# A change to a kernel

A Trainium2 kernel in raw Bass. Each change is traced through the code before it is run; then its result is given, and at the end why.

## The inputs

From the reference program:

~~~python
D_MODEL = 1024
BATCH = 1
SEQ = 512
DEPTH = 2
N_MIXERS = 2
EPS = 1e-6
A_EXPAND = 2
A_WIDTH = A_EXPAND * D_MODEL
A_CHUNK = 128
A_HEADS = 16
A_HEAD_DIM = A_WIDTH // A_HEADS
B_GROUPS = ((128, 1), (512, 4), (2048, 16))
B_N_GROUPS = len(B_GROUPS)
B_HEADS = 16
B_HEAD_DIM = 64
B_WIDTH = B_HEADS * B_HEAD_DIM
B_QKV = B_N_GROUPS * 3 * B_WIDTH
B_TOTAL_HEADS = B_N_GROUPS * B_HEADS
REL_BUCKETS = 32
REL_EXACT = 8
REL_MAX_DISTANCE = 1024
N_A_LAYERS = (DEPTH + 1) // 2
N_B_LAYERS = DEPTH // 2
NEG_INF = -1e30
N_MEM = 256
N_A_LAYERS_2 = DEPTH // 2
N_B_LAYERS_2 = DEPTH - N_A_LAYERS_2
QBLOCK = 128
TOK_HEADS = 12
HEAD_DIM = 64
MEM_HEADS = 4
MEM_HEAD_DIM = 64
TOK_WIDTH = TOK_HEADS * HEAD_DIM
MEM_WIDTH = MEM_HEADS * MEM_HEAD_DIM
MIX_WIDTH = TOK_WIDTH + MEM_WIDTH
MLA_Q_RANK = 256
MLA_KV_RANK = 128
MLA_NOPE = 64
MLA_ROPE = 32
MLA_V = HEAD_DIM
ROPE_THETA = 10000.0
MLA_IN = MLA_Q_RANK + MLA_KV_RANK + MLA_ROPE + MEM_WIDTH
NSA_GROUPS = 2
NSA_BRANCHES = 3
def setup_inputs(seed=0):
    out = dict(first_inputs(seed))
    for name, value in second_inputs(seed + 1).items():
        if name != "x":
            out[name + "_2"] = value
    return out
def setup_inputs(seed=0):
    import zlib
    import numpy as np
    out = dict(_drawn_inputs(seed))
    spreads = {}
    factors = {'mla_q_norm_g_2': 8.0,
     'mla_kv_norm_g_2': 8.0,
     'cmp_pos_2': 5.051,
     'cmp_b1_2': 28.338,
     'mem_2': 2.824,
     'w_mem_kv_2': 2.788}
    for name, (base, spread) in spreads.items():
        noise = np.random.default_rng([zlib.crc32(name.encode()), seed]).standard_normal(out[name].shape)
        drawn = base * np.exp(spread * noise) if base else spread * noise
        out[name] = __import__('jax').numpy.asarray(drawn.astype(out[name].dtype))
    for name, factor in factors.items():
        out[name] = (out[name] * factor).astype(out[name].dtype)
    return out
~~~

## The kernel

This version passes the check below. Parts that the changes do not touch are left out, as marked.

~~~python
import math
from contextlib import ExitStack
import numpy as np
import concourse.bass as bass
from concourse import mybir
F32 = mybir.dt.float32
F32R = mybir.dt.float32r
ALU = mybir.AluOpType
ACT = mybir.ActivationFunctionType
AX = mybir.AxisListType
P = 128
SEQ, D = 512, 1024
TT = SEQ // P
KD = D // P
# ... lines 15 to 22 left out
N_MEM = 256
HEADS = 12
MLA_QR, MLA_KVR, MLA_NOPE, MLA_ROPE = 256, 128, 64, 32
# ... lines 26 to 45 left out
class Counts:
    def __init__(self, known):
        self.known, self.total, self.value = known, {}, {}
    def step(self, name, *labels, by=1):
        self.total[name] = self.total.get(name, 0) + by
        for label in labels or (None,):
            self.value[name, label] = self.total[name]
        return by
# ... lines 54 to 60 stand in the diff
    cmp_pt_copied cmp_scored cmp_shifted cmp_weighted dve_step exp_done
    g_read gains_loaded gate_read group_diffs group_exps group_weights
    h1_zeroed half_ready head_turned heads_turned hidden_high hidden_split
    hot_loaded ident_loaded kv_copied kv_kept kvf_read masked
    maxed mem_high mem_kv_back mem_kv_copied mem_kv_stored mem_loaded
    mem_split mem_turned mix_const0 mix_ready mix_split ngates_read
    nq_read nsa_const o0_permuted o1_weighted o_read p_turned
# ... lines 68 to 78 left out
    panels, ids = [], {}
# ... lines 80 to 95 left out
    for part, c in (("u", 0), ("u", 1), ("g", 0), ("g", 1), ("u", 2), ("g", 2), ("u", 3), ("g", 3)):
# ... lines 97 to 100 left out
        for hf in range(2):
# ... lines 102 to 144 left out
        for kk in range(2):
# ... lines 146 to 154 left out
def build(nc, A, out, scratch, ctx, counts):
    step, at = counts.step, counts.at
    sem = {name: ctx.enter_context(nc.semaphore(name)) for name in SIGNALS.split()}
    panels, ids, widths = weight_panels(A)
    base = [(nc.sbuf_base + 63) // 64 * 64]
    def at_off(name, shape, off, dt=F32):
        return nc.alloc_sbuf_tensor_at(name, shape, dt, offset=off)
    def place(nbytes):
        base[0] += nbytes
        return base[0] - nbytes
    KB = 1024
    ident = at_off("ident", [P, P], place(512))
# ... lines 167 to 169 left out
    XTH = at_off("xt_high", [P, KD, SEQ], xt0, F32R)
    XTL = at_off("xt_low", [P, KD, SEQ], xt0 + 16 * KB, F32R)
    gb0 = place(8 * KB)
    GB = [at_off(f"gain{i}", [P, D], gb0 + 4 * KB * i) for i in range(2)]
    r0 = place(8 * KB)
    R = [at_off(f"row{i}", [P, D], r0 + 4 * KB * i) for i in range(2)]
    G = at_off("gate_rows", [P, 4, 512], r0)
    raw0 = place(16 * KB)
    RAW = [at_off(f"raw{i}", [P, 2048], raw0 + 8 * KB * i) for i in range(2)]
    w0 = place(32 * KB)
    WH = [at_off(f"w_high{i}", [P, 2048], w0 + 8 * KB * i, F32R) for i in range(2)]
    WL = [at_off(f"w_low{i}", [P, 2048], w0 + 16 * KB + 8 * KB * i, F32R) for i in range(2)]
# ... lines 182 to 187 stand in the diff
    HTL = at_off("hidden_low", [P, KF, SEQ], rg + 44 * KB, F32R)
    ps = [ctx.enter_context(nc.psum_tensor(f"bank{i}", [P, 512], F32)) for i in range(8)]
# ... lines 190 to 197 left out
    BS = at_off("b_s_all", [P, 2048], r0)
    MTH = at_off("mem_high", [P, KD, N_MEM], rg + 32 * KB, F32R)
    MTL = at_off("mem_low", [P, KD, N_MEM], rg + 40 * KB, F32R)
    KVS = at_off("mem_kv_out", [P, 2, 4, N_MEM], rg + 48 * KB)
    MEM = at_off("mem_rows", [P, 2, D], rg + 56 * KB)
# ... lines 203 to 215 stand in the diff
    bS = at_off("b_norm", [P, TT, 16], rg + 80 * KB + 2304)
# ... lines 217 to 224 stand in the diff
    ZR = at_off("mla_c", [P, TT, 416], r0)
# ... lines 226 to 285 left out
    SS = small[:, 0:16]
# ... lines 287 to 299 left out
    def task(scores, view, scale, bias, heads, turns, values, finish, width):
        return dict(scores=scores, view=view, scale=scale, bias=bias, heads=heads, turns=turns,
                    values=values, finish=finish, width=width)
    def heads_of(rows, t, h0, n):
        return rows[:, t, :].rearrange("p (h d) -> p h d", d=64)[:, h0:h0 + 2 * n - 1:2, :]
    def keys_reversed(w, h0, n, lo, hi):
# ... lines 306 to 311 stand in the diff
                for j in range(4):
                    sc, hd, tn, va = [], [], [], []
                    for e in range(2):
                        h = 4 * (j // 2) + 2 * e + j % 2
                        s = 64 * (j % 2)
                        sc.append((e * 256 + lo, e * 256 + hi, bQT[s:s + 64, h // 2, P * b:P * b + P],
# ... lines 318 to 347 left out
    def row_task(out, q, k, scale, bias, W, v, pair, o, t, gate=None, first=True, last=True):
        n = len(out)
        s = n % 8
        tk = task([(0, W, q, k)], lambda t, W=W: t[:, 0:W], scale, bias,
                  [(0, W, NM[:, s:s + 1], DS[:, s:s + 1])],
                  [(P * w, P) for w in range(W // P)],
                  [v(w) for w in range(W // P)], gate, (NM[:, s:s + 1], 1, 0))
        tk.update(bank=6 + pair % 2, rows=slice(o, o + 64), cols=slice(P * t, P * t + P), first=first, last=last,
                  pair=pair, opens=o == 0 and t == 0 and first, closes=o == 64 and t == TT - 1 and last)
# ... lines 357 to 365 left out
    def mla_tasks():
        out = []
        for j in range(HEADS // 2):
            for t in range(TT):
                for h in (2 * j, 2 * j + 1):
                    W = P * (t + 1)
# ... lines 372 to 375 left out
    def nsa_tasks():
        out = []
        for i in range(HEADS // 2):
            for t in range(TT):
                for br in range(2):
                    for g in range(2):
                        W = P * (t + 1)
# ... lines 383 to 387 left out
    ATT = {}
    for g in range(3):
        for hf in range(2):
# ... lines 391 to 398 left out
        sp.dma_start(ident[:], A["ident"]).then_inc(sem["ident_loaded"], step("ident_loaded", by=16))
# ... lines 400 to 407 left out
                sp.wait_ge(sem["w_low_ready"], at("w_low_ready", g - 2))
# ... lines 409 to 420 left out
    def _(pe):
        def mm3(o, lh, ll, rh, rl, start, stop):
            pe.matmul(o, lh, rh, start=start, stop=False, skip_group_check=True)
            pe.matmul(o, lh, rl, start=False, stop=False, skip_group_check=True)
            return pe.matmul(o, ll, rh, start=False, stop=stop, skip_group_check=True)
        def early_half(name, jobs, s, panel_done=True):
            g = ids[name][0]
            pe.wait_ge(sem["w_low_ready"], at("w_low_ready", g))
# ... lines 429 to 439 left out
                ins.then_inc(sem["product_done"], step("product_done", ("panel", g)))
        def product(name, nk, jobs, free, after_rows=None, between=None):
            gs = ids[name]
            for i, g in enumerate(gs):
                if between and i == 1:
                    between()
                if after_rows and i == 0:
                    early_half(name, jobs, after_rows)
                    continue
                pe.wait_ge(sem["w_low_ready"], at("w_low_ready", g))
                for j, (o, operands) in enumerate(jobs):
                    if i == 0:
                        free(j)
                    for kk in range(nk):
                        ins = mm3(o, *operands(kk, i * nk + kk, WH[g % 2], WL[g % 2]),
                                  i == 0 and kk == 0, i == len(gs) - 1 and kk == nk - 1)
                    last = i == len(gs) - 1
                    labels = ([("acc", name, j)] if last else []) + ([("panel", g)] if j == len(jobs) - 1 else [])
                    if labels:
                        ins.then_inc(sem["product_done"], step("product_done", *labels))
        def feature(w, c, xh, xl, n=SEQ):
            def operands(kk, k, wh, wl):
                a = kk * w + c
                return wh[:, a:a + P], wl[:, a:a + P], xh[:, k, 0:n], xl[:, k, 0:n]
            return operands
        def token(w, c, n, tokens, xh, xl):
            def operands(kk, k, wh, wl):
                a = kk * w + c
                return xh[:, k, tokens], xl[:, k, tokens], wh[:, a:a + n], wl[:, a:a + n]
            return operands
        def down(name, kt, hh, hl, ready, free, s):
# ... lines 471 to 480 left out
                pe.wait_ge(sem["w_low_ready"], at("w_low_ready", g))
# ... lines 482 to 485 left out
                ins.then_inc(sem["product_done"], step("product_done", ("panel", g)))
            for t in range(TT):
# ... lines 488 to 492 left out
                        pe.wait_ge(sem["w_low_ready"], at("w_low_ready", g))
# ... lines 494 to 496 left out
                labels = [("acc", name, t)]
                if t == TT - 1:
                    labels += [("panel", gs[-2]), ("panel", gs[-1])]
                ins.then_inc(sem["product_done"], step("product_done", *labels))
            for t in (TT - 2, TT - 1):
                turn_row(s, t)
        def turn_row(s, t):
# ... lines 504 to 508 left out
            for k in range(KD):
# ... lines 510 to 557 stand in the diff
            for u in range(N // 2 + 3):
                if u < N // 2:
                    a, b = 2 * u, 2 * u + 1
                    if u >= 2:
                        pe.wait_ge(sem["masked"], at("masked", (name, b - 4)))
                    for n in (a, b):
                        (lo, hi, q, k), = tasks[n]["scores"]
                        pe.matmul(ps[n % 4][:, lo:hi], q, k, start=True,
                                  stop=True).then_inc(sem["scored"], step("scored", (name, n)))
                if 2 <= u < N // 2 + 2:
                    for m in (2 * u - 4, 2 * u - 3):
                        pe.wait_ge(sem["p_scaled"], at("p_scaled", (name, m)))
                        if m >= 2:
                            pe.wait_ge(sem["pt_copied"], at("pt_copied", (name, m - 2)))
                        for i, (c, w) in enumerate(tasks[m]["turns"]):
                            ins = pe.transpose(ps[4 + m % 2][0:w, i * P:(i + 1) * P], SBs[m % 6][:, c:c + w], ident[:])
                        ins.then_inc(sem["p_turned"], step("p_turned", (name, m)))
                if u >= 3:
                    a, b = 2 * u - 6, 2 * u - 5
                    pe.wait_ge(sem["pt_copied"], at("pt_copied", (name, b)))
                    if tasks[a]["opens"] and tasks[a]["pair"] >= 2:
                        pe.wait_ge(sem["pair_split"], at("pair_split", (name, tasks[a]["pair"] - 2)))
                    parts = len(tasks[a]["values"])
                    for i in range(parts):
                        for m in (a, b):
                            tk = tasks[m]
                            ins = pe.matmul(ps[tk["bank"]][tk["rows"], tk["cols"]], tk["values"][i],
                                            PTs[m % 4][:, i * P:(i + 1) * P],
# ... lines 586 to 594 stand in the diff
                pe.wait_ge(sem["mix_ready"], at("mix_ready", (name, t)))
                for k in range(KD):
                    ins = pe.transpose(ps[2 * t + k // 4][:, (k % 4) * P:(k % 4 + 1) * P],
                                       src[:, t, k * P:(k + 1) * P], ident[:])
                ins.then_inc(sem["turned"], step("turned", (name, t)))
        def bias_rows():
# ... lines 601 to 606 left out
            ins.then_inc(sem["bias_multiplied"], step("bias_multiplied"))
# ... lines 608 to 632 left out
        setA, setB = (0, 1, 2, 3), (4, 5, 6, 7)
# ... lines 634 to 641 left out
                pe.wait_ge(sem["bias_copied"], at("bias_copied"))
# ... lines 643 to 668 left out
        for c in range(4):
            if c >= 2:
                product(("u", c), 4, [(ps[setB[j]][:], feature(512, j * P, XTH, XTL)) for j in range(4)],
                        lambda j, c=c: pe.wait_ge(sem["spatial_read"], at("spatial_read", 12 + j)) if c == 2 else pe.wait_ge(sem["u_read"], at("u_read", (c - 1, j))))
            product(("g", c), 4, [(ps[setA[j]][:], feature(512, j * P, XTH, XTL)) for j in range(4)],
                    lambda j, c=c: pe.wait_ge(sem["spatial_read"], at("spatial_read", 8 + j)) if c == 0 else pe.wait_ge(sem["g_read"], at("g_read", (c - 1, j))))
        def gmlp_free():
# ... lines 676 to 709 stand in the diff
            f = (l, i)
            for c in range(5):
                product(("gate", l, i, c), 4, [(ps[setA[j]][:], feature(512, j * P, XTH, XTL)) for j in range(4)],
# ... lines 713 to 720 left out
            def free():
                pe.wait_ge(sem["up_read"], at("up_read", (f, 5, 1)))
            down(("down", l, i), KF, HTH, HTL,
                 lambda k: pe.wait_ge(sem["hidden_split"], at("hidden_split", (f, k // 4))) if k % 4 == 0 else None, free, then)
# ... lines 725 to 744 left out
                    def operands(kk, k, wh, wl):
                        return (CTH[:, 2, tile(t)], CTL[:, 2, tile(t)], wh[:, n * 512:n * 512 + 512],
                                wl[:, n * 512:n * 512 + 512])
# ... lines 748 to 778 left out
                pe.wait_ge(sem["w_low_ready"], at("w_low_ready", g))
# ... lines 780 to 791 left out
                ins.then_inc(sem["product_done"], step("product_done", *labels))
# ... lines 793 to 858 left out
    def _(act):
        done = [0]
        def prepare(g):
            while done[0] <= min(g, len(panels) - 1):
                n = done[0]
                act.wait_ge(sem[f"panel_loaded{n % 2}"], at(f"panel_loaded{n % 2}", n))
                if n >= 2:
                    act.wait_ge(sem["product_done"], at("product_done", ("panel", n - 2)))
                w = widths[n]
                act.activation(WH[n % 2][:, 0:w], RAW[n % 2][:, 0:w], ACT.Copy).then_inc(sem["w_high_ready"], step("w_high_ready", n))
                done[0] += 1
        def after(name, j, labels_only=False):
            if j == 0:
                prepare(ids[name][-1] + 1)
            act.wait_ge(sem["product_done"], at("product_done", ("acc", name, j)))
        def split_turned(s, t, hh, perm=False):
            act.wait_ge(sem["turned"], at("turned", (s, t)))
            for b in range(2):
                dst = hh[:, 4 * b:4 * b + 4, t:SEQ:4] if perm else hh[:, 4 * b:4 * b + 4, t * P:(t + 1) * P]
                ins = act.activation(dst, ps[2 * t + b][:].rearrange("p (k n) -> p k n", k=4), ACT.Copy)
            ins.then_inc(sem["turned_high"], step("turned_high", (s, t)))
        def rows(s, y=None):
# ... lines 881 to 883 left out
            for t in range(TT + 1):
                if t < TT:
                    if kind in ("post", "post_pre"):
                        act.wait_ge(sem["product_done"], at("product_done", ("acc", y, t)))
# ... lines 888 to 891 left out
                        for half in range(2):
                            ins = act.activation(R[t % 2][:, 512 * half:512 * half + 512], ps[2 * t + half][:], ACT.Square,
                                                 accum_out=SS[:, 4 * t + half:4 * t + half + 1])
# ... lines 895 to 902 left out
                    if kind in ("pre", "post_pre"):
                        act.activation(R[t % 2][:], X[:, t, :], ACT.Square,
                                              accum_out=SS[:, 4 * t + 2:4 * t + 3]).then_inc(sem["squared_x"], step("squared_x", (s, t)))
                if y and t == TT - 1:
                    act.wait_ge(sem["product_done"], at("product_done", ("acc", y, t)))
                    prepare(ids[y][-1] + 1)
                if t >= 1 and s != "l12":
# ... lines 910 to 933 stand in the diff
            HH = MIX[name][0]
            for n in range(N + 8):
                if n < N:
                    act.wait_ge(sem["masked"], at("masked", (name, n)))
                    for a, b, m, d in tasks[n]["heads"]:
                        ins = act.activation(SBs[n % 6][:, a:b], SBs[n % 6][:, a:b], ACT.Exp, bias=m, scale=-1.0,
                                             accum_out=d)
                    ins.then_inc(sem["exp_done"], step("exp_done", (name, n)))
                if 4 <= n < N + 4:
                    m = n - 4
                    act.wait_ge(sem["p_turned"], at("p_turned", (name, m)))
                    if m >= 4:
                        act.wait_ge(sem["weighted"], at("weighted", (name, m - 4)))
                    w = P * len(tasks[m]["turns"])
                    act.activation(PTs[m % 4][:, 0:w], ps[4 + m % 2][:, 0:w], ACT.Copy).then_inc(sem["pt_copied"], step("pt_copied", (name, m)))
# ... lines 949 to 954 left out
                        act.wait_ge(sem["weighted"], at("weighted", (name, n - 8)))
# ... lines 956 to 984 left out
        def g_part(c):
# ... lines 986 to 992 left out
            for j in range(4):
                h = 4 * c + j
                act.wait_ge(sem["y_multiplied"], at("y_multiplied", h))
                act.activation(YH[:, h, :], U[:, c % 2, j, :], ACT.Copy).then_inc(sem["y_high_ready"], step("y_high_ready", h))
# ... lines 997 to 1005 left out
        rows("s1", "a_out")
        act.wait_ge(sem["xt_ready"], at("xt_ready", ("s1", TT - 1)))
        act.wait_ge(sem["rows_done"], at("rows_done", ("s1", TT - 1)))
        for src, dst, a in ((XTH, XWH, SEQ - 64), (XTH, XWH, 0), (XTL, XWL, SEQ - 64), (XTL, XWL, 0)):
# ... lines 1010 to 1037 stand in the diff
            f = (l, i)
            for c in range(6):
                gname = ("gate", l, i, c) if c < 5 else ("last", l, i)
                ng = 4 if c < 5 else 2
                for j in range(ng):
                    after(gname, j)
                    if c:
                        act.wait_ge(sem["hidden_split"], at("hidden_split", (f, c - 1)))
                    act.activation(G[:, j, :], ps[j][:], ACT.Silu).then_inc(sem["gate_read"], step("gate_read", (f, c, j)))
# ... lines 1047 to 1057 left out
        for t in range(TT):
# ... lines 1059 to 1062 left out
            act.activation(mPT[0][:, 0:256], ZR[:, t, 0:256], ACT.Square,
                                  accum_out=SS[:, t:t + 1]).then_inc(sem["c_read"], step("c_read", t))
# ... lines 1065 to 1102 left out
        ins = act.activation(VV[:, :, 0, :], ps[3][:].rearrange("p (t n) -> p t n", t=TT), ACT.Copy)
# ... lines 1104 to 1158 left out
    def _(dve):
        done = [0]
        chain = [0]
        def prepare(g):
            while done[0] <= min(g, len(panels) - 1):
                n = done[0]
                w = widths[n]
                dve.wait_ge(sem["w_high_ready"], at("w_high_ready", n))
                dve.tensor_tensor(WL[n % 2][:, 0:w], RAW[n % 2][:, 0:w], WH[n % 2][:, 0:w].bitcast(F32),
                                         ALU.subtract).then_inc(sem["w_low_ready"], step("w_low_ready", n))
                done[0] += 1
# ... lines 1170 to 1173 left out
        def after(name, j):
            if j == 0:
                prepare(ids[name][-1] + 1)
            dve.wait_ge(sem["product_done"], at("product_done", ("acc", name, j)))
# ... lines 1178 to 1184 left out
        def rows(s, y=None):
# ... lines 1186 to 1188 left out
            for t in range(TT + 1):
# ... lines 1190 to 1194 left out
                        dve.wait_ge(sem["product_done"], at("product_done", ("acc", y, t)))
# ... lines 1196 to 1227 left out
                                                        in1=GB[0 if kind == "pre" else 1][:], op0=ALU.mult, op1=ALU.mult).then_inc(sem["rows_done"], step("rows_done", (s, t)))
                if y and t == TT - 1:
# ... lines 1230 to 1264 stand in the diff
            HH, HL = MIX[name]
            for n in range(N + 9):
                if n < N:
                    tk = tasks[n]
                    m_ap = tk["width"][0]
                    sb, sc = tk["view"](SBs[n % 6]), tk["view"](ps[n % 4])
                    if name == "nsa" and n < 96 and n % 16 == 0:
                        i = n // 16
                        if i >= 2:
                            dve.wait_ge(sem["masked"], at("masked", (name, 16 * (i - 1) - 1)))
# ... lines 1275 to 1280 left out
                        dve.wait_ge(sem["p_turned"], at("p_turned", (name, n - 6)))
                    dve.wait_ge(sem["scored"], at("scored", (name, n)))
                    if tk["bias"] is not None:
                        ins = dve.tensor_tensor_reduce(sb, sc, tk["bias"], -tk["scale"], BIG, ALU.add, ALU.min, m_ap)
                    else:
                        ins = dve.tensor_scalar(sb, sc, -tk["scale"], BIG, ALU.mult, ALU.min, accum_out=m_ap)
                    ins.then_inc(sem["masked"], step("masked", (name, n)))
                if 2 <= n < N + 2:
                    m = n - 2
                    tk = tasks[m]
                    rd = RD[:, m % 8:m % 8 + 1]
                    dve.wait_ge(sem["exp_done"], at("exp_done", (name, m)))
# ... lines 1293 to 1300 left out
                    dve.wait_ge(sem["weighted"], at("weighted", (name, n - 8)))
                    dve.tensor_tensor(nOC[:, j, :], ps[tasks[n - 8]["bank"]][:], nOC[:, j, :],
                                      ALU.add).then_inc(sem["pair_summed"], step("pair_summed", j))
# ... lines 1304 to 1322 left out
                dve.wait_ge(sem["bias_multiplied"], at("bias_multiplied"))
                dve.tensor_copy(BROW[0:16, 0:384], ps[4][0:16, 0:384])
                dve.tensor_copy(BROW[0:16, 384:896], ps[5][0:16, :]).then_inc(sem["bias_copied"], step("bias_copied"))
# ... lines 1326 to 1331 left out
        dve.wait_ge(sem["bias_stored"], at("bias_stored"))
# ... lines 1333 to 1356 left out
        dve.wait_ge(sem["b_s_loaded"], at("b_s_loaded"))
        dve.wait_ge(sem["mem_kv_stored"], at("mem_kv_stored"))
        for h in range(A_HEADS):
            dve.wait_ge(sem["spatial_done"], at("spatial_done", h))
            bias = BS[:, h * P:h * P + P].rearrange("p (c n) -> p c n", c=1).to_broadcast([P, TT, P])
# ... lines 1362 to 1381 left out
        y_part(2)
# ... lines 1383 to 1398 stand in the diff
        link(dve.tensor_tensor(bS[:], bS[:], bD[:, 2], ALU.add))
        link(dve.reciprocal(bS[:], bS[:]))
# ... lines 1401 to 1424 stand in the diff
            ins.then_inc(sem["mix_ready"], step("mix_ready", ("b", t)))
# ... lines 1426 to 1438 left out
                    dve.wait_ge(sem["product_done"], at("product_done", ("acc", uname, j if c < 5 else j + 2)))
# ... lines 1440 to 1531 left out
        dve.wait_ge(sem["product_done"], at("product_done", ("acc", "nsa_gates", 0)))
# ... lines 1533 to 1543 left out
        def keep(t):
            dve.wait_ge(sem["cmp_weighted"], at("cmp_weighted", t))
            cols = slice(t * P, t * P + P)
            dve.tensor_copy(nOC[:, 0:4, cols], ps[4][:].rearrange("p (j n) -> p j n", j=4))
            dve.tensor_copy(nOC[:, 4:6, cols], ps[5][:, 0:256].rearrange("p (j n) -> p j n", j=2)).then_inc(sem["cmp_o_read"], step("cmp_o_read", t))
# ... lines 1549 to 1573 left out
        def load(dst, src, name, label=None):
# ... lines 1575 to 1609 left out
        pool.wait_ge(sem["bias_copied"], at("bias_copied"))
        for g in range(3):
            load(scratch[f"bias{g}"], BROW[0:16, BIAS_AT[g]:BIAS_AT[g] + BIAS_W[g]], "bias_stored")
        pool.wait_ge(sem["bias_stored"], at("bias_stored"))
# ... lines 1614 to 1632 left out
                    pool.wait_ge(sem["masked"], at("masked", (prev, len(ATT[prev][0]) - 1)))
# ... lines 1634 to 1636 left out
                pool.wait_ge(sem["bias_loaded"], at("bias_loaded", (g, hf)))
                if (g, hf) == (0, 1):
                    pool.wait_ge(sem["o_read"], at("o_read", (("b", 0, 1), 15)))
                    pool.wait_ge(sem["exp_done"], at("exp_done", (("b", 0, 1), 15)))
# ... lines 1641 to 1673 left out
        pool.wait_ge(sem["product_done"], at("product_done", ("panel", ids["down", 0, 1][-3])))
# ... lines 1675 to 1711 left out
    for g, (w, at) in enumerate(zip(BIAS_W, BIAS_AT)):
# ... lines 1713 to 1757 left out
~~~

## The check

Each version is built for the chip and then run in the instruction-level simulator with its race detector on. The run must end, and the outputs must be finite and agree with the reference within bounds. A version can fail by a data race, a semaphore race, a deadlock, NaN or inf, wrong values, a read of memory that it has not written, or a refusal by the build. The simulator fills memory that was never written with NaN and refuses most reads of bytes that still belong to an earlier tile.

## Change 1, to the kernel above

~~~diff
--- before.py
+++ after.py
@@ -54,7 +54,7 @@
     def at(self, name, label=None):
         return self.known[name, label] if self.known else 1
 SIGNALS = """
-    b_s_loaded bgate_read bias_copied bias_loaded bias_multiplied bias_stored
+    b_s_loaded bgate_read gate_kept bias_copied bias_loaded bias_multiplied bias_stored
     bk_read blocks_ready bq_read bv_read c_high c_normed
     c_read c_rows c_split c_turned cmp_done cmp_exp
     cmp_hidden_done cmp_hidden_ready cmp_kept cmp_o_read cmp_p_ready cmp_p_turned
@@ -182,6 +182,7 @@
     kept0 = place(3 * KB)
     KCT = at_off("cmp_keys", [P, NC], kept0)
     VC4 = at_off("cmp_values", [P, 2, 64], kept0 + 256)
+    pt0 = place(2 * KB)
     rg = place(88 * KB)
     assert base[0] <= nc.sbuf_usable_end, base[0]
     HTH = at_off("hidden_high", [P, KF, SEQ], rg, F32R)
@@ -203,13 +204,13 @@
     BROW = at_off("bias_rows", [P, BIAS_ALL], rg + 72 * KB)
     HOT = at_off("bucket_hot", [P, BIAS_ALL], rg + 76 * KB)
     RB = at_off("rel_table", [P, 48], rg + 80 * KB)
-    bQT = at_off("b_q_t", [P, 4, SEQ], rg)
-    bKT = at_off("b_k_t", [P, 4, SEQ], rg + 8 * KB)
+    bQs = [at_off(f"b_q_t{i}", [P, 4, SEQ], a) for i, a in enumerate((rg, r0))]
+    bKs = [at_off(f"b_k_t{i}", [P, 4, SEQ], a) for i, a in enumerate((rg + 8 * KB, rg + 56 * KB))]
     bV = at_off("b_v_rows", [P, TT, 512], rg + 16 * KB)
     bO = [at_off(f"b_o{g}", [P, TT, D], rg + (24 + 16 * g) * KB) for g in range(3)]
     bON = at_off("b_o0_natural", [P, TT, D], rg + 40 * KB)
     bSB = [at_off(f"b_p{i}", [P, 512], rg + a * KB) for i, a in enumerate((72, 74, 84, 86))]
-    bPT = [at_off(f"b_pt{i}", [P, 512], rg + (76 + 2 * i) * KB) for i in range(2)]
+    bPT = [at_off(f"b_pt{i}", [P, 512], a) for i, a in enumerate((rg + 76 * KB, rg + 78 * KB, pt0, kept0))]
     bM = at_off("b_negmax", [P, 3, TT, 16], rg + 80 * KB)
     bD = at_off("b_sums", [P, 3, TT, 16], rg + 80 * KB + 768)
     bE = at_off("b_weights", [P, 3, TT, 16], rg + 80 * KB + 1536)
@@ -217,8 +218,8 @@
     bMN = at_off("b_negmax_natural", [P, TT, 16], rg + 83 * KB)
     bDN = at_off("b_sums_natural", [P, TT, 16], rg + 83 * KB + 256)
     BG = at_off("b_bias", [P, 2048], gb0)
-    XWH = at_off("xt_wrap_high", [P, KD, P], r0, F32R)
-    XWL = at_off("xt_wrap_low", [P, KD, P], r0 + 4 * KB, F32R)
+    XWH = at_off("xt_wrap_high", [P, KD, P], rg + 24 * KB, F32R)
+    XWL = at_off("xt_wrap_low", [P, KD, P], rg + 28 * KB, F32R)
     bG = at_off("b_gate", [P, TT, D], rg)
     bHH = at_off("b_y_high", [P, KD, SEQ], rg + 40 * KB, F32R)
     bHL = at_off("b_y_low", [P, KD, SEQ], rg + 56 * KB, F32R)
@@ -306,6 +307,7 @@
         return bass.AP(BG, h0 * w + w - 1 - lo, [[2048, P], [2 * w, n], [-1, hi - lo]])
     def dilated_tasks(g, hf):
         out = []
+        bQT, bKT = bQs[(2 * g + hf) % 2], bKs[(g, hf) == (0, 1)]
         if g == 0:
             for b in range(TT):
                 lo, hi = (64 if b == 0 else 0), (192 if b == TT - 1 else 256)
@@ -510,48 +512,56 @@
                 ins = pe.transpose(ps[2 * t + k // 4][:, (k % 4) * P:(k % 4 + 1) * P],
                                    src[:, k * P:(k + 1) * P], ident[:])
             ins.then_inc(sem["turned"], step("turned", (s, t)))
-        def attend(name, first, last):
+        def attend_slot(name, s):
             tasks, SBs, PTs = ATT[name]
             N = len(tasks)
-            def turn(m):
+            if s % 2 == 0 and s < N:
+                if s == 0:
+                    pe.wait_ge(sem["bk_read"], at("bk_read", (name[1], name[2], 3)))
+                else:
+                    pe.wait_ge(sem["masked"], at("masked", (name, s - 1)))
+                count = len(tasks[s]["scores"])
+                for e in range(count):
+                    for m in (s, s + 1):
+                        a, b, q, k = tasks[m]["scores"][e]
+                        ins = pe.matmul(ps[4 + m % 2][:, a:b], q, k, start=True, stop=True)
+                        if e == count - 1:
+                            ins.then_inc(sem["scored"], step("scored", (name, m)))
+            if 2 <= s < N + 2:
+                m = s - 2
                 pe.wait_ge(sem["exp_done"], at("exp_done", (name, m)))
-                if m >= 2:
-                    pe.wait_ge(sem["pt_copied"], at("pt_copied", (name, m - 2)))
+                if m >= 1:
+                    pe.wait_ge(sem["pt_copied"], at("pt_copied", (name, m - 1)))
                 for i, (a, w) in enumerate(tasks[m]["turns"]):
-                    ins = pe.transpose(ps[4 + m % 2][0:w, i * P:(i + 1) * P], SBs[m % 4][:, a:a + w], ident[:])
+                    ins = pe.transpose(ps[6][0:w, i * P:(i + 1) * P], SBs[m % 4][:, a:a + w], ident[:])
                 ins.then_inc(sem["p_turned"], step("p_turned", (name, m)))
-            def weigh(m):
-                pe.wait_ge(sem["pt_copied"], at("pt_copied", (name, m)))
-                if m >= 2:
-                    pe.wait_ge(sem["o_read"], at("o_read", (name, m - 2)))
-                for c, parts in tasks[m]["values"]:
-                    for i, (K, a, v) in enumerate(parts):
-                        ins = pe.matmul(ps[6 + m % 2][:, c:c + 64], PTs[m % 2][0:K, a:a + P], v,
-                                        start=i == 0, stop=i == len(parts) - 1)
-                ins.then_inc(sem["weighted"], step("weighted", (name, m)))
-            for u in range(first, last):
-                if u < N // 2:
-                    n = 2 * u
-                    if u < 2:
-                        pe.wait_ge(sem["bv_read"], at("bv_read", (name[1], name[2], n + 1)))
-                    else:
-                        pe.wait_ge(sem["masked"], at("masked", (name, n - 3)))
-                    count = len(tasks[n]["scores"])
-                    for e in range(count):
-                        for m in (n, n + 1):
-                            a, b, q, k = tasks[m]["scores"][e]
-                            ins = pe.matmul(ps[m % 4][:, a:b], q, k, start=True, stop=True)
-                            if e == count - 1:
-                                ins.then_inc(sem["scored"], step("scored", (name, m)))
-                if 2 <= u < N // 2 + 2:
-                    m = 2 * u - 4
-                    turn(m)
-                    if m:
-                        weigh(m - 1)
-                    turn(m + 1)
-                    weigh(m)
-                if u == N // 2 + 2:
-                    weigh(N - 1)
+            if s % 2 and 5 <= s < N + 4:
+                if s == 5:
+                    pe.wait_ge(sem["bv_read"], at("bv_read", (name[1], name[2], 3)))
+                else:
+                    pe.wait_ge(sem["o_read"], at("o_read", (name, s - 6)))
+                for m in (s - 5, s - 4):
+                    pe.wait_ge(sem["pt_copied"], at("pt_copied", (name, m)))
+                    for c, parts in tasks[m]["values"]:
+                        o = 256 * (m % 2) + c
+                        for i, (K, a, v) in enumerate(parts):
+                            ins = pe.matmul(ps[7][:, o:o + 64], PTs[m % 4][0:K, a:a + P], v,
+                                            start=i == 0, stop=i == len(parts) - 1)
+                    ins.then_inc(sem["weighted"], step("weighted", (name, m)))
+        def product_beside(name, jobs, free, attention, slot):
+            gs = ids[name]
+            for i, g in enumerate(gs):
+                pe.wait_ge(sem["w_low_ready"], at("w_low_ready", g))
+                for j, (o, operands) in enumerate(jobs):
+                    if i == 0:
+                        free(j)
+                    for kk in range(4):
+                        ins = mm3(o, *operands(kk, i * 4 + kk, WH[g % 2], WL[g % 2]), i == 0 and kk == 0, i == 1 and kk == 3)
+                    labels = ([("acc", name, j)] if i else []) + ([("panel", g)] if j == len(jobs) - 1 else [])
+                    if labels:
+                        ins.then_inc(sem["product_done"], step("product_done", *labels))
+                    attend_slot(attention, slot)
+                    slot += 1
         def attend_pairs(name):
             tasks, SBs, PTs = ATT[name]
             N = len(tasks)
@@ -586,9 +596,6 @@
                                             start=tk["first"] and i == 0, stop=tk["last"] and i == parts - 1)
                             if i == parts - 1:
                                 ins.then_inc(sem["weighted"], step("weighted", (name, m)))
-        def attend_tail(name):
-            half = len(ATT[name][0]) // 2
-            attend(name, half, half + 3)
         def turn_mix(name):
             src = mixes[name][0]
             for t in range(TT):
@@ -676,34 +683,32 @@
             pe.wait_ge(sem["u_read"], at("u_read", (3, 3)))
             pe.wait_ge(sem["g_read"], at("g_read", (3, 3)))
         down("a_out", 16, YH, YL, lambda k: pe.wait_ge(sem["y_split"], at("y_split", k)), gmlp_free, "s1")
-        for g in range(3):
-            for hf in range(2):
-                prev = None if (g, hf) == (0, 0) else (("b", g, hf - 1) if hf else ("b", g - 1, 1))
-                if prev:
-                    pe.wait_ge(sem["masked"], at("masked", (prev, len(ATT[prev][0]) - 1)))
-                product(("b", g, hf, "q"), 4, [(ps[setA[j]][:], feature(512, j * P, XTH, XTL)) for j in range(4)],
-                        lambda j: None, None if prev else "s1",
-                        (lambda prev=prev: attend_tail(prev)) if prev else None)
-                product(("b", g, hf, "k"), 4, [(ps[setB[j]][:], feature(512, j * P, XTH, XTL)) for j in range(4)],
-                        lambda j, prev=prev: pe.wait_ge(sem["o_read"], at("o_read", (prev, len(ATT[prev][0]) - 1))) if prev else None)
-                if g == 0:
-                    pe.wait_ge(sem["wrap_ready"], at("wrap_ready"))
-                    jobs = [(ps[setA[0]][:], token(512, 0, 512, slice(0, P), XWH, XWL))]
-                    jobs += [(ps[setA[t]][:], token(512, 0, 512, slice(t * P - 64, t * P + 64), XTH, XTL))
-                             for t in range(1, TT)]
-                else:
-                    jobs = [(ps[setA[t]][:], token(512, 0, 512, slice(t, SEQ, 4), XTH, XTL)) for t in range(TT)]
-                product(("b", g, hf, "v"), 4, jobs, lambda j, g=g, hf=hf: pe.wait_ge(sem["bq_read"], at("bq_read", (g, hf, j))))
-                pe.wait_ge(sem["bk_read"], at("bk_read", (g, hf, 3)))
-                attend(("b", g, hf), 0, len(ATT["b", g, hf][0]) // 2)
-        last = ("b", 2, 1)
+        def b_jobs(g, part):
+            if part in "qk":
+                return [(ps[j][:], feature(512, j * P, XTH, XTL)) for j in range(4)]
+            if g == 0:
+                return [(ps[0][:], token(512, 0, 512, slice(0, P), XWH, XWL))] + [
+                    (ps[t][:], token(512, 0, 512, slice(t * P - 64, t * P + 64), XTH, XTL)) for t in range(1, TT)]
+            return [(ps[t][:], token(512, 0, 512, slice(t, SEQ, 4), XTH, XTL)) for t in range(TT)]
+        product(("b", 0, 0, "q"), 4, b_jobs(0, "q"), lambda j: None, "s1")
+        product(("b", 0, 0, "k"), 4, b_jobs(0, "k"), lambda j: pe.wait_ge(sem["bq_read"], at("bq_read", (0, 0, j))))
+        pe.wait_ge(sem["wrap_ready"], at("wrap_ready"))
+        product(("b", 0, 0, "v"), 4, b_jobs(0, "v"), lambda j: pe.wait_ge(sem["bk_read"], at("bk_read", (0, 0, j))))
+        prev = (0, 0)
+        for g, hf in ((0, 1), (1, 0), (1, 1), (2, 0), (2, 1)):
+            f = (g, hf)
+            product_beside(("b", g, hf, "q"), b_jobs(g, "q"),
+                           lambda j: pe.wait_ge(sem["bv_read"], at("bv_read", (*prev, j))), ("b", *prev), 0)
+            product_beside(("b", g, hf, "k"), b_jobs(g, "k"),
+                           lambda j: pe.wait_ge(sem["bq_read"], at("bq_read", (*f, j))), ("b", *prev), 8)
+            product_beside(("b", g, hf, "v"), b_jobs(g, "v"),
+                           lambda j: pe.wait_ge(sem["bk_read"], at("bk_read", (*f, j))), ("b", *prev), 16)
+            prev = f
         for c in range(2):
-            product(("b_gate", c), 4, [(ps[4 * c + t][:], token(512, 0, 512, slice(t, SEQ, 4), XTH, XTL))
-                                       for t in range(TT)],
-                    lambda j, c=c: pe.wait_ge(sem["masked"], at("masked", (last, len(ATT[last][0]) - 1))) if c == 0 else
-                    pe.wait_ge(sem["o_read"], at("o_read", (last, len(ATT[last][0]) - 1))),
-                    None, (lambda: attend_tail(last)) if c == 0 else None)
-        pe.wait_ge(sem["bgate_read"], at("bgate_read", 1))
+            product_beside(("b_gate", c), [(ps[t][:], token(512, 0, 512, slice(t, SEQ, 4), XTH, XTL)) for t in range(TT)],
+                           lambda j, c=c: pe.wait_ge(sem["gate_kept"], at("gate_kept", j)) if c else
+                           pe.wait_ge(sem["bv_read"], at("bv_read", (2, 1, j))), ("b", 2, 1), 8 * c)
+        pe.wait_ge(sem["bgate_read"], at("bgate_read"))
         turn_mix("b")
         down("b_out", 8, bHH, bHL, lambda k: None, lambda: pe.wait_ge(sem["mix_split"], at("mix_split", ("b", TT - 1))), "s2")
         def ffn(l, i, s, then, between=None):
@@ -910,24 +915,21 @@
                     split_turned(s, t - 1, XTH)
                 if y and t == TT - 1:
                     prepare(ids[y][-1] + 2)
-        def attend(name):
+        def attend_slot(name, s):
             tasks, SBs, PTs = ATT[name]
             N = len(tasks)
-            for n in range(N + 3):
-                if n < N:
-                    act.wait_ge(sem["maxed"], at("maxed", (name, n)))
-                    for a, b, m, d in tasks[n]["heads"]:
-                        ins = act.activation(SBs[n % 4][:, a:b], SBs[n % 4][:, a:b], ACT.Exp, bias=m, accum_out=d)
-                    ins.then_inc(sem["exp_done"], step("exp_done", (name, n)))
-                if n == 3:
-                    prepare(ids[name + ("v",)][-1] + 2)
-                if n >= 3:
-                    m = n - 3
-                    act.wait_ge(sem["p_turned"], at("p_turned", (name, m)))
-                    if m >= 2:
-                        act.wait_ge(sem["weighted"], at("weighted", (name, m - 2)))
-                    w = P * len(tasks[m]["turns"])
-                    act.activation(PTs[m % 2][:, 0:w], ps[4 + m % 2][:, 0:w], ACT.Copy).then_inc(sem["pt_copied"], step("pt_copied", (name, m)))
+            if 2 <= s < N + 2:
+                m = s - 2
+                act.wait_ge(sem["p_turned"], at("p_turned", (name, m)))
+                if m >= 4:
+                    act.wait_ge(sem["weighted"], at("weighted", (name, m - 4)))
+                w = P * len(tasks[m]["turns"])
+                act.activation(PTs[m % 4][:, 0:w], ps[6][:, 0:w], ACT.Copy).then_inc(sem["pt_copied"], step("pt_copied", (name, m)))
+            if s < N:
+                act.wait_ge(sem["maxed"], at("maxed", (name, s)))
+                for a, b, m, d in tasks[s]["heads"]:
+                    ins = act.activation(SBs[s % 4][:, a:b], SBs[s % 4][:, a:b], ACT.Exp, bias=m, accum_out=d)
+                ins.then_inc(sem["exp_done"], step("exp_done", (name, s)))
         def attend_pairs(name):
             tasks, SBs, PTs = ATT[name]
             N = len(tasks)
@@ -1010,28 +1012,54 @@
             b = 0 if a else 64
             ins = act.activation(dst[:, :, b:b + 64], src[:, :, a:a + 64].bitcast(F32), ACT.Copy)
         ins.then_inc(sem["wrap_ready"], step("wrap_ready"))
-        for g in range(3):
-            for hf in range(2):
+        def keep(g, hf, part, j):
+            if part == "q":
+                act.activation(bQs[(2 * g + hf) % 2][:, j, :], ps[j][:], ACT.Copy).then_inc(sem["bq_read"], step("bq_read", (g, hf, j)))
+            if part == "k":
+                act.activation(bKs[(g, hf) == (0, 1)][:, j, :], ps[j][:], ACT.Copy).then_inc(sem["bk_read"], step("bk_read", (g, hf, j)))
+            if part == "v":
+                act.activation(bV[:, j, :], ps[j][:], ACT.Copy).then_inc(sem["bv_read"], step("bv_read", (g, hf, j)))
+        for part in "qkv":
+            for j in range(4):
+                after(("b", 0, 0, part), j)
+                keep(0, 0, part, j)
+            prepare(ids["b", 0, 0, part][-1] + 2)
+        prev = (0, 0)
+        for g, hf in ((0, 1), (1, 0), (1, 1), (2, 0), (2, 1)):
+            for i, part in enumerate("qkv"):
+                name = ("b", g, hf, part)
                 for j in range(4):
-                    after(("b", g, hf, "q"), j)
-                    act.activation(bQT[:, j, :], ps[j][:], ACT.Copy).then_inc(sem["bq_read"], step("bq_read", (g, hf, j)))
-                prepare(ids["b", g, hf, "q"][-1] + 2)
+                    attend_slot(("b", *prev), 8 * i + j)
+                prepare(ids[name][0] + 2)
                 for j in range(4):
-                    after(("b", g, hf, "k"), j)
-                    act.activation(bKT[:, j, :], ps[4 + j][:], ACT.Copy).then_inc(sem["bk_read"], step("bk_read", (g, hf, j)))
-                prepare(ids["b", g, hf, "k"][-1] + 2)
-                for t in range(4):
-                    after(("b", g, hf, "v"), t)
-                    act.activation(bV[:, t, :], ps[t][:], ACT.Copy).then_inc(sem["bv_read"], step("bv_read", (g, hf, t)))
-                attend(("b", g, hf))
+                    act.wait_ge(sem["product_done"], at("product_done", ("acc", name, j)))
+                    keep(g, hf, part, j)
+                    attend_slot(("b", *prev), 8 * i + 4 + j)
+                prepare(ids[name][1] + 2)
+            prev = (g, hf)
+        last = ("b", 2, 1)
+        for j in range(4):
+            attend_slot(last, j)
+        prepare(ids["b_gate", 0][0] + 2)
+        for j in range(4):
+            act.wait_ge(sem["product_done"], at("product_done", ("acc", ("b_gate", 0), j)))
+            if j == 2:
+                act.wait_ge(sem["scored"], at("scored", (last, len(ATT[last][0]) - 1)))
+            act.activation(bG[:, j, 0:512], ps[j][:], ACT.Copy).then_inc(sem["gate_kept"], step("gate_kept", j))
+            attend_slot(last, 4 + j)
+        prepare(ids["b_gate", 0][1] + 2)
+        attend_slot(last, 8)
         act.wait_ge(sem["group_diffs"], at("group_diffs"))
         act.activation(bE[:], bE[:], ACT.Exp).then_inc(sem["group_exps"], step("group_exps"))
-        for c in range(2):
-            for t in range(TT):
-                after(("b_gate", c), t)
-                ins = act.activation(bG[:, t, 512 * c:512 * c + 512], ps[4 * c + t][:], ACT.Silu)
-            ins.then_inc(sem["bgate_read"], step("bgate_read", c))
-            prepare(ids["b_gate", c][-1] + 2)
+        attend_slot(last, 9)
+        act.wait_ge(sem["gate_kept"], at("gate_kept", 3))
+        act.activation(bG[:, :, 0:512], bG[:, :, 0:512], ACT.Silu)
+        prepare(ids["b_gate", 1][0] + 2)
+        for j in range(4):
+            act.wait_ge(sem["product_done"], at("product_done", ("acc", ("b_gate", 1), j)))
+            ins = act.activation(bG[:, j, 512:1024], ps[j][:], ACT.Silu)
+        ins.then_inc(sem["bgate_read"], step("bgate_read"))
+        prepare(ids["b_gate", 1][1] + 2)
         turned_mix("b")
         rows("s2", "b_out")
         def ffn(l, i):
@@ -1230,35 +1258,34 @@
                     prepare(ids[y][-1] + 1)
                 if t >= 1 and s != "l12":
                     low_turned(s, t - 1, XTH, XTL, "xt_ready")
-        def attend(name):
+        def attend_slot(name, s):
             tasks, SBs, PTs = ATT[name]
             N = len(tasks)
-            for n in range(N + 5):
-                if n < N:
+            if s % 2 == 0 and s < N:
+                if s == 0:
+                    dve.wait_ge(sem["bias_loaded"], at("bias_loaded", name[1:]))
+                for n in (s, s + 1):
                     tk = tasks[n]
                     m_ap, nh, b = tk["width"]
                     if n >= 4:
                         dve.wait_ge(sem["p_turned"], at("p_turned", (name, n - 4)))
                     if name[1] == 0 and (n < 4 or n >= 12):
-                        if n < 4 and name[2] == 1:
-                            dve.wait_ge(sem["p_turned"], at("p_turned", (("b", 0, 0), 12 + n)))
                         c = 0 if n < 4 else 192
                         dve.memset(SBs[n % 4][:].rearrange("p (e c) -> p e c", e=2)[:, :, c:c + 64], 0.0)
                     dve.wait_ge(sem["scored"], at("scored", (name, n)))
                     sv = tk["view"]
-                    dve.scalar_tensor_tensor(out=sv(SBs[n % 4][:]), in0=sv(ps[n % 4][:]), scalar=tk["scale"],
+                    dve.scalar_tensor_tensor(out=sv(SBs[n % 4][:]), in0=sv(ps[4 + n % 2][:]), scalar=tk["scale"],
                                              in1=tk["bias"], op0=ALU.mult, op1=ALU.add).then_inc(sem["masked"], step("masked", (name, n)))
                     dve.wait_ge(sem["masked"], at("masked", (name, n)))
                     dve.tensor_reduce(m_ap, sv(SBs[n % 4][:]), AX.X, ALU.max, negate=True).then_inc(sem["maxed"], step("maxed", (name, n)))
-                if n == 5:
-                    prepare(ids[name + ("v",)][-1] + 2)
-                if n >= 5:
-                    m = n - 5
+            if s % 2 and 5 <= s < N + 4:
+                for m in (s - 5, s - 4):
                     kind, dst, arg = tasks[m]["finish"]
                     if m == 0 and name == ("b", 1, 0):
                         dve.wait_ge(sem["o0_permuted"], at("o0_permuted"))
                     dve.wait_ge(sem["weighted"], at("weighted", (name, m)))
-                    dve.tensor_copy(dst, ps[6 + m % 2][:, 0:arg].rearrange("p (h d) -> p h d", d=64)).then_inc(sem["o_read"], step("o_read", (name, m)))
+                    o = 256 * (m % 2)
+                    dve.tensor_copy(dst, ps[7][:, o:o + arg].rearrange("p (h d) -> p h d", d=64)).then_inc(sem["o_read"], step("o_read", (name, m)))
         def attend_pairs(name):
             tasks, SBs, PTs = ATT[name]
             N = len(tasks)
@@ -1383,16 +1410,29 @@
         prepare(ids["u", 3][-1] + 2)
         y_part(3)
         rows("s1", "a_out")
-        for g in range(3):
-            for hf in range(2):
-                prepare(ids["b", g, hf, "v"][-1] + 1)
-                dve.wait_ge(sem["bias_loaded"], at("bias_loaded", (g, hf)))
-                attend(("b", g, hf))
+        prepare(ids["b", 0, 0, "v"][-1] + 2)
+        prev = (0, 0)
+        for g, hf in ((0, 1), (1, 0), (1, 1), (2, 0), (2, 1)):
+            for i, part in enumerate("qkv"):
+                for half in range(2):
+                    for j in range(4):
+                        attend_slot(("b", *prev), 8 * i + 4 * half + j)
+                    prepare(ids["b", g, hf, part][half] + 2)
+            prev = (g, hf)
+        last = ("b", 2, 1)
+        for j in range(4):
+            attend_slot(last, j)
+        prepare(ids["b_gate", 0][0] + 2)
+        for j in range(4, 8):
+            attend_slot(last, j)
+        dve.wait_ge(sem["maxed"], at("maxed", (last, len(ATT[last][0]) - 1)))
         link(dve.tensor_tensor(bS[:], bM[:, 0], bM[:, 1], ALU.min))
         link(dve.tensor_tensor(bS[:], bS[:], bM[:, 2], ALU.min))
         for g in range(3):
             ins = dve.tensor_tensor(bE[:, g], bS[:], bM[:, g], ALU.subtract)
         ins.then_inc(sem["group_diffs"], step("group_diffs"))
+        prepare(ids["b_gate", 0][1] + 2)
+        attend_slot(last, 9)
         dve.wait_ge(sem["group_exps"], at("group_exps"))
         link(dve.tensor_tensor(bD[:], bD[:], bE[:], ALU.mult))
         link(dve.tensor_tensor(bS[:], bD[:, 0], bD[:, 1], ALU.add))
@@ -1401,24 +1441,22 @@
         for g in range(3):
             ins = dve.tensor_tensor(bE[:, g], bE[:, g], bS[:], ALU.mult)
         ins.then_inc(sem["group_weights"], step("group_weights"))
+        attend_slot(last, 11)
         dve.wait_ge(sem["group_weights"], at("group_weights"))
-        prepare(ids["b_gate", 0][-1] + 1)
+        dve.wait_ge(sem["o_read"], at("o_read", (last, len(ATT[last][0]) - 1)))
+        prepare(ids["b_gate", 1][0] + 2)
         def weighted(g, t):
             o = bO[g][:, t, :].rearrange("p (h d) -> p h d", d=64)
             w = bE[:, g, t, :].rearrange("p (h d) -> p h d", d=1).to_broadcast([P, 16, 64])
             return o, w
         for t in range(TT):
-            if t == 1:
-                prepare(ids["b_gate", 0][-1] + 2)
-            if t == 2:
-                prepare(ids["b_gate", 1][-1] + 1)
             for g in (0, 2):
                 o, w = weighted(g, t)
                 link(dve.tensor_tensor(o, o, w, ALU.mult))
             link(dve.tensor_tensor(bO[0][:, t, :], bO[0][:, t, :], bO[2][:, t, :], ALU.add))
             dve.wait_ge(sem["o1_weighted"], at("o1_weighted", t))
             link(dve.tensor_tensor(bO[0][:, t, :], bO[0][:, t, :], bO[1][:, t, :], ALU.add))
-        dve.wait_ge(sem["bgate_read"], at("bgate_read", 1))
+        dve.wait_ge(sem["bgate_read"], at("bgate_read"))
         prepare(ids["b_gate", 1][-1] + 2)
         for t in range(TT):
             ins = dve.tensor_tensor(bO[0][:, t, :], bO[0][:, t, :], bG[:, t, :], ALU.mult)
~~~

### Trace

1. The diff, hunk by hunk.
- `SIGNALS` gains `gate_kept`.
- `pt0 = place(2 * KB)` adds 2048 bytes per partition before `rg`.
- `bQs` lies at `rg` and `r0`; `bKs` at `rg+8K` and `rg+56K`; `bPT` grows to four, the last two at `pt0` and `kept0`. `XWH`/`XWL` move from `r0` to `rg+24K`..`rg+32K`.
- `dilated_tasks` picks `bQs[(2g+hf)%2]` and `bKs[1]` only for (0,1).
- PE: `attend_slot`: scores in banks 4/5, transposes in bank 6, weighted values in bank 7 (two halves of 256 columns). `product_beside` runs a product in banks 0-3, one slot after each job. `attend_tail` goes.
- ACT, DVE: slot versions; `keep`; `b_gate` 0 is copied raw and Silu'd later; `bgate_read` becomes one increment.

2. Space. The visible places plus the new 2 KiB are large, but lines 167-169 are left out, so the total cannot be formed. `assert base[0] <= nc.sbuf_usable_end` would catch an overflow. Open.

3. `XWH` at `rg+24K` lies inside `bO[0]`. Is `bO[0]` written while (0,1)'s v product still reads `XWH`? The permutation into it sits behind pool's `o_read` wait on `(("b", 0, 1), 15)`. That value needs (0,1)'s weighted products, which need `bv_read` of (0,1), which follows that v product. The destination of group 0's finish is in omitted lines; `bON` at `rg+40K` and the `o0_permuted` wait fit it. No clash is shown.

4. `bQs[1]` at `r0` overlays `R`. ACT waits `rows_done` of ("s1", 3) before the wrap copies, hence before `keep(0, 1, "q", ...)`. Closed by that wait for DVE's writes of `R`, and by ACT's `turned` waits in `split_turned` for PE's reads of it.

5. `bKs[0]` serves (1,0), (1,1), (2,0) and (2,1). Does `keep(1, 1, "k", 0)` overwrite keys that (1,0) still scores with? The final ACT calls stop at slot 9 (`s < N + 2`) and DVE's at slot 11 (`s < N + 4`), which indicates N = 8 for group 2; group 1 has the same shape of jobs, though its task lines are omitted. With N = 8, scores end in slot 6, and k's acc for j=0 follows slot 11. The Trainium skill's TensorE page has matmuls start and complete in program order, so that product signal covers the scores. For (1,0), the 16-task attention (0,1) reads `bKs[1]`.

6. `bV`, one buffer. N=16: values are read in slots 5..19. The v acc of j=0 comes after slot 19 and before slot 20, so `keep(..., "v", 0)` is later than the last read.

7. `bG` covers `bKs[0]` from j=2 (byte 8K). ACT has `if j == 2: act.wait_ge(sem["scored"], ...)` on the last task. With N=8 the PE gives it in slot 6, after `masked` of 5 (DVE slot 4), which needs nothing beyond it. No cycle.

8. Removed wait on `p_turned` of (0,0) task 12+n before the memsets of (0,1). DVE passes slot 19 of (0,0), `weighted` of 14 and 15, before (0,1) slot 0. PE order puts those transposes earlier. Covered.

9. Deadlock in the slots. PE slot s needs `masked(s-1)` (DVE slot s-2), `exp_done(s-2)` (ACT slot s-2), `pt_copied(s-3)` (ACT slot s-1), `o_read(s-6)` (DVE slot s-2). ACT slot s needs `p_turned(s-2)` and `maxed(s)`, DVE slot s needs `scored` and `weighted` of PE slot s. First trip s=0, middle s=9 and last s=19 all point backwards. ACT's acc of q j precedes PE slot 4+j, which needs only ACT slot 3+j, done already. ACT prepares k0 after slot 3, where panel q0 is signalled before PE slot 3. Progress holds, and in the gate phase too: DVE slot 11 needs PE slot 11, fed by ACT slot 9.

10. Scores in banks 4/5: task s and s+1 go out together after `masked(s-1)`, so both earlier reads are finished. DVE waits `scored(s)`, which is signalled after the last pass e=count-1 for m=s; the matmul still to come, for s+1, writes the other bank. Safe.

11. Bank 6: a transpose of m waits `pt_copied(m-1)`, so PE and ACT alternate. ACT copies all 128 partitions even if a turn is narrower; s1's row t=3 filled bank 6 earlier with `turn_row` (`ps[2 * t + k // 4]`, columns 0..511). No unwritten bytes.

12. Bank 7. PE, at odd s: `for m in (s - 5, s - 4)`, writing `ps[7][:, o:o + 64]` with `o = 256 * (m % 2) + c`, and `ins.then_inc(sem["weighted"], ...)` inside the m loop. DVE: `dve.wait_ge(sem["weighted"], at("weighted", (name, m)))` then `dve.tensor_copy(dst, ps[7][:, o:o + arg]...)`, likewise inside its m loop. Does anything hold PE's m+1 until DVE's copy of m is done?
 First trip s=5: PE weighs task 0 into columns from 0, increments to label 0, waits `pt_copied` of task 1, and weighs task 1 into columns from 256. Transposes of tasks 0..3 were already issued by then and ACT's copy of task 1 belongs to its slot 3, so that wait is normally already met. DVE at label 0 reads columns 0.. of bank 7 at once, while task 1's matmuls write the same bank on the same partitions.

13. The only wait of PE on DVE there is `o_read(s - 6)`, which for s=7 is task 1: it protects the next pair, not the second member of the same pair. At s=19 task 14 is read while task 15 is written. The old code used `ps[6 + m % 2]`, so the two tasks lay in different banks. The columns do not overlap, but the PSUM page says two engines on one bank × quadrant collide whether the columns are shared or not, and that the hardware does not arbitrate. The output has 128 partitions, all four quadrants. ACT's `pt_copied` gives no order with DVE either.

14. Accumulation bits in bank 7: each group of parts finishes before the next `start`, so the cleared bits of the finished group do no harm. Products hold open groups in banks 0-3 only.

15. `kept0` under `bPT[3]`: `KCT` and `VC4` belong to the later compressed attention; their writers are omitted. Not counted.

16. Weighing. The slot schedule, reused Q/K/V buffers and gate copies trace clean on the printed lines. The one unordered pair is DVE's read of one half of bank 7 against PE's write of the other, recurring in every pair of tasks from (0,0) tasks 0 and 1 on. A check at bank granularity should report it as a PSUM bank conflict; one that looked only at bytes would let it through, which leaves some chance of a pass. The forecast is a race at bank 7.

Verdict before the run: it fails with a data race (chance of passing: 27 in 100).

### Result

The version failed with a data race.

~~~text
PsumBankConflict: PSUM bank conflict (core 0): DVE READ(bank7) and the earlier PE WRITE(bank7) both use PSUM bank 7, partitions 0-31, and nothing orders them: the earlier instruction is PE instruction #2335 and engine DVE is only synchronized with PE instructions through #2331.
Prior Instruction I-3258 :  PE Matmult out=[dt.float32@bank7_set+320:[[512, 128], [1, 64]]] in=[dt.float32@b_v_rows_89_set+704:[[2048, 128], [1, 64]], dt.float32@b_pt1_99_set+384:[[512, 128], [1, 128]]] start_tensor_calc=False stop_tensor_calc=True tile_size=(128, 128) tile_position=(0, 0)  update:S[weighted]++1
Current Instruction I-19860 : DVE TensorCopy wait:S[weighted]>=1 out=[dt.float32@b_o0_natural_93_set:[[4096, 128], [128, 2], [1, 64]]] in=[dt.float32@bank7_set:[[512, 128], [1, 128]]]  update:S[o_read]++1
~~~

## Trying a fix

Steps 12 and 13 found this: DVE's copy from `bank7_set` waits `weighted>=1`, task 0, so it is ordered through PE #2331 only, while PE #2335 writes column 320 from `b_pt1`, task 1. Both copies must wait for the pair's second increment, task `s - 4`.

~~~diff
--- before.py
+++ after.py
@@ -1284,5 +1284,5 @@
                     if m == 0 and name == ("b", 1, 0):
                         dve.wait_ge(sem["o0_permuted"], at("o0_permuted"))
-                    dve.wait_ge(sem["weighted"], at("weighted", (name, m)))
+                    dve.wait_ge(sem["weighted"], at("weighted", (name, s - 4)))
                     o = 256 * (m % 2)
                     dve.tensor_copy(dst, ps[7][:, o:o + arg].rearrange("p (h d) -> p h d", d=64)).then_inc(sem["o_read"], step("o_read", (name, m)))
~~~

Both copies of a pair now follow its last matmul, and `o_read(s - 6)` already holds the next pair until both are read. No cycle arises: PE slot s needs ACT slot s-2 and DVE slot s-2, not the copies of slot s. Across attentions, `masked` of task 1 orders bank 7. The remaining risk is a second fault hidden behind this one, in the omitted pool lines or under `kept0` and `r0`; it seems the smaller possibility. Chance of passing: 79 in 100.

The patched version passed the check.

The run confirms that both copies now follow the pair's last matmul; it was in the simulator, not on a chip. This cures the fault by ordering the first copy after the second task's matmuls, giving up only the overlap of the first copy with the second task's matmuls. The wait at the second copy is already met. The forecast's "PE slot s needs ACT slot s-2" is incomplete: `pt_copied` of `m - 1` comes from ACT slot s-1, still no cycle.

## Why change 1 failed

The deciding rule is on the Trainium skill's PSUM page and in the message: two engines may not use one bank and quadrant at once, disjoint columns included. Before the change, `ps[6 + m % 2]` put consecutive tasks in different banks, so a wait per task was enough. A chip would be harmed if the accesses overlap: that page reports `PSUM_COLLISION` and mostly wrong data for such reads (this kernel on a chip: not run).

The trace in hindsight. Steps 12 and 13 decided it, and they hold. Step 16's doubt about a check that looks only at bytes is settled: the message reports a conflict on columns that do not overlap. The patched version settles, for the check, the space total left open in step 2 and the `kept0` overlay not counted in step 15. Steps 3 and 5 rested partly on left-out lines, the destination of group 0's finish and the task counts of groups 1 and 2. The message shows task 0's copy going to `b_o0_natural`, which fits step 3; beyond that their conclusions are borne out only by the pass in the simulator.

To carry over. When a change packs two tasks that had separate PSUM banks into halves of one bank, check that each read of one half by another engine is ordered against every write to the other half, either the read after the write or the write after the read, since disjoint columns do not separate two engines in one bank and quadrant.
